# A change to a kernel

A Trainium2 kernel in raw Bass. Each change is traced through the code before it is run; then its result is given, and at the end why.

## The inputs

From the reference program:

~~~python
D_MODEL = 1024
BATCH = 1
SEQ = 256
DEPTH = 1
GRID_W = 64
CTX_LEN = 256
ATTN_WIDTH = 512
N_HEADS = 8
N_KV_HEADS = 2
HEAD_DIM = ATTN_WIDTH // N_HEADS
KV_REP = N_HEADS // N_KV_HEADS
KV_WIDTH = N_KV_HEADS * HEAD_DIM
CONV_WIDTH = D_MODEL - ATTN_WIDTH
CONV_HEADS = 8
CONV_K = 3
MIX_WIDTH = ATTN_WIDTH + CONV_WIDTH
IN_COLS = ATTN_WIDTH + 2 * KV_WIDTH + 3 * CONV_WIDTH
ROPE_THETA = 10000.0
ROPE_AXIS_DIM = HEAD_DIM // 2
ROPE_FREQS = ROPE_AXIS_DIM // 2
Q_BLOCK = 128
N_GROUPS = 4
EXPERTS_PER_GROUP = 8
N_EXPERTS = N_GROUPS * EXPERTS_PER_GROUP
TOP_K = 2
D_EXPERT = 768
MOE_BLOCK = 128
N_MOD = 6
EPS = 1e-6
CHUNK = 64
D_FF = 2816
FFN_RES_WEIGHT = 0.5
ADA_SUBLAYERS = 3
ADA_WIDTH = ADA_SUBLAYERS * 3 * D_MODEL
MLA_HEADS = 8
MLA_Q_RANK = 256
MLA_KV_RANK = 128
MLA_NOPE = 64
MLA_ROPE = 32
MLA_V = 64
CA_HEADS = 8
CA_HEAD_DIM = 64
CA_LEFT_CHUNKS = 8
CA_BAND = CA_LEFT_CHUNKS + 1
MAX_REL_DIST = 256
CA_WIDTH = CA_HEADS * CA_HEAD_DIM
NEG_INF = -1e30
def setup_inputs(seed=0):
    out = dict(first_inputs(seed))
    for name, value in second_inputs(seed + 1).items():
        if name != "x":
            out[name + "_2"] = value
    return out
def setup_inputs(seed=0):
    import zlib
    import numpy as np
    out = dict(_drawn_inputs(seed))
    spreads = {}
    factors = {'norm1_g': 4.949,
     'q_norm_g': 8.0,
     'k_norm_g': 8.0,
     'attn_out_g': 6.32,
     'conv_out_g': 8.0,
     'norm2_g': 4.715,
     'final_g': 2.836,
     'mla_q_norm_2': 8.0,
     'mla_kv_norm_2': 2.829,
     'rel_bias_2': 4.384,
     'ffn2_norm_2': 3.848}
    for name, (base, spread) in spreads.items():
        noise = np.random.default_rng([zlib.crc32(name.encode()), seed]).standard_normal(out[name].shape)
        drawn = base * np.exp(spread * noise) if base else spread * noise
        out[name] = __import__('jax').numpy.asarray(drawn.astype(out[name].dtype))
    for name, factor in factors.items():
        out[name] = (out[name] * factor).astype(out[name].dtype)
    return out
~~~

## The kernel

This version passes the check below. Parts that the changes do not touch are left out, as marked.

~~~python
import concourse.bass as bass
from concourse import mybir
from contextlib import ExitStack
F32 = mybir.dt.float32
F32R = mybir.dt.float32r
BF16 = mybir.dt.bfloat16
I32 = mybir.dt.int32
U32 = mybir.dt.uint32
ALU = mybir.AluOpType
ACT = mybir.ActivationFunctionType
AX_X = mybir.AxisListType.X
P = 128
T = 256
D = 1024
KD = D // P
EPS = 1e-6
N_GROUPS, GROUP_SIZE = 4, 8
N_EXPERTS = N_GROUPS * GROUP_SIZE
# ... lines 19 to 22 left out
D_FF = 2816
FF_CHUNK = 256
FF_LOOPS = (D_FF // FF_CHUNK - 1) // 2
# ... lines 26 to 35 left out
def const_offsets():
    at, out = 0, {}
    for name, width in CONST_COLS:
        out[name] = (at, width)
        at += width
    return out, at
# ... lines 42 to 63 left out
JOB = {name: j for j, name in enumerate(JOBS)}
assert len(JOB) == len(JOBS)
RING = 6
SLOT_W = 4096
# ... lines 68 to 75 left out
def ring_places():
    place, loads = {}, [0] * RING
    for part, items in (("pre", PRE), ("ada", [(f"ada{i}", f"row_ada{i}") for i in range(4)]), ("mid", MID)):
        for at, (name, _) in enumerate(items):
            s = at % RING
# ... lines 81 to 84 left out
            place[(part, name)] = (s, loads[s])
    return place
def mixed_blocks_kernel(nc, ins, out):
    C, n_const = const_offsets()
    PLACE = ring_places()
    with ExitStack() as ctx:
        def sb(name, shape, dt=F32):
            return ctx.enter_context(nc.sbuf_tensor(name, shape, dt))
        sems = {}
        def sem(name):
            if name not in sems:
                sems[name] = ctx.enter_context(nc.semaphore(name))
            return sems[name]
        consts = sb("consts", [P, n_const])
        rows_a = sb("rows_a", [N_ROWS_A, P])
        rows_b = sb("rows_b", [N_ROWS_B, P])
        cols_a = sb("cols_a", [P, N_ROWS_A])
        cols_b = sb("cols_b", [P, N_ROWS_B])
        xT = sb("xT", [P, KD, T])
        hT = sb("hT", [P, KD, T])
        squares = sb("squares", [P, KD, T])
# ... lines 106 to 111 stand in the diff
        warmed = sb("warmed", [1, 32])
        cond2 = sb("cond2", [P, KD])
        mod = sb("mod", [P, 6 * KD])
        mod_ctx = sb("mod_ctx", [P, 2 * KD])
        ada = sb("ada", [P, 9 * KD])
        gains = sb("gains", [P, 3 * KD])
        mod_acc = sb("mod_acc", [P, 2, 512])
        stats = sb("stats", [P, 3, 3, 16])
        router = sb("router", [P, KD, 36])
        route = sb("route", [P, 2, 168])
        picked = sb("picked", [P, 2, 40])
        picked_i = sb("picked_i", [P, 2, 8], U32)
        busiest = sb("busiest", [1, 1], I32)
        zeros = sb("zeros", [P, 512], BF16)
# ... lines 126 to 135 stand in the diff
            return w.rearrange("p (k g n) -> p k g n", k=KD, g=2)[:, :, :, half * P:(half + 1) * P]
        def ring(slot):
            return arena[:, slot * SLOT_W:(slot + 1) * SLOT_W]
        def ring_w(part, name):
            return ring(PLACE[(part, name)][0]).rearrange("p (k n) -> p k n", k=KD)
        EW = KD * D_EXPERT
        def expert_w(u):
            base = 3 * EW * u
            gate = arena[:, base:base + EW].rearrange("p (k n) -> p k n", k=KD)
            up = arena[:, base + EW:base + 2 * EW].rearrange("p (k n) -> p k n", k=KD)
            down = arena[:, base + 2 * EW:base + 3 * EW].rearrange("p (k n) -> p k n", k=6)
            return gate, up, down
        temp_at = [RING * SLOT_W]
        def temp(*shape):
            n = 1
            for s in shape:
                n *= s
            a = arena[:, temp_at[0]:temp_at[0] + n]
            temp_at[0] += n
            assert temp_at[0] <= ARENA
            if len(shape) == 1:
# ... lines 157 to 165 left out
        x_rows, ctx_rows = temp(2, D), temp(2, D)
# ... lines 167 to 175 left out
        temp_at[0] = RING * SLOT_W
# ... lines 177 to 199 left out
        ff_act = small[:, 512:1024].rearrange("p (b t) -> p b t", b=2)
        bank = [ctx.enter_context(nc.psum_tensor(f"bank{i}", [P, 512], F32)) for i in range(8)]
        bias_scratch = nc.dram_tensor("bias_scratch", (8, 512), F32, kind="Internal").ap()
        def K(name):
            at, width = C[name]
            return consts[:, at:at + width]
# ... lines 206 to 209 left out
        def job_bank(name):
            return bank[JOB[name] % 4]
# ... lines 212 to 250 left out
        def chunked(ap, lo, hi):
            return ap[:, lo:hi].rearrange("(k p) n -> p k n", p=P)
        @block.sync
        def _(sp):
            readers = {}
            def load(part, name, src, reader, width=512, k=KD):
                slot, use = PLACE[(part, name)]
                if slot in readers:
                    wait_item_read(sp, readers[slot])
                dst = ring(slot).rearrange("p (k n) -> p k n", k=k)[:, :, 0:width]
# ... lines 261 to 267 left out
            for name, reader in PRE:
                if name in win:
                    at, width = win[name]
                    load("pre", name, chunked(w_in, at, at + width), reader, width)
                elif name.startswith("w_out"):
                    at = 512 * int(name[-1])
                    load("pre", name, chunked(w_out, at, at + 512), reader)
                else:
                    at = seg[name] if name in seg else 512 * int(name[-1])
                    load("pre", name, chunked(w_mod, at, at + 512), reader)
# ... lines 278 to 284 left out
            def load_down(u, e):
                _, _, down = expert_w(u)
                sp.dma_start(down, w_down[bass.ds(e, 1)].rearrange("a (k p) n -> p (a k) n", p=P))\
# ... lines 288 to 303 left out
            with sp.Fori(1, N_EXPERTS // 2) as it:
# ... lines 305 to 308 left out
            with sp.If(most > SLOTS):
                with sp.Fori(1, PASSES) as ps:
                    with sp.Fori(0, N_EXPERTS // 2) as it:
                        for u in range(2):
                            load_expert(u, it * 2 + u, ps * N_EXPERTS + it * 2 + u - 1)
                sp.wait_ge(sem("gate_up_done"), PASSES * N_EXPERTS)
                sp.wait_ge(sem("down_done"), PASSES * N_EXPERTS)
            w_ada = ins["w_ada_2"][0]
            sp.wait_ge(sem("gate_up_done"), N_EXPERTS - 1)
            sp.wait_ge(sem("down_done"), N_EXPERTS - 1)
            for i in range(4):
                load("ada", f"ada{i}", chunked(w_ada, 512 * i, 512 * i + 512), f"row_ada{i}")
            def load_ff_in(slot, w, c, key):
                dst = ring(slot).rearrange("p (k g n) -> p k g n", k=KD, g=2)
# ... lines 323 to 325 left out
            def load_ff_out(slot, w, c, key):
                dst = ring(slot)[:, 0:2 * D].rearrange("p (k n) -> p k n", k=2)
                sp.dma_start(dst, w[bass.ds(c * FF_CHUNK, FF_CHUNK), :].rearrange("(k p) n -> p k n", p=P))\
                  .then_inc(sem(f"{key}_out_full{slot}"), 16)
            def load_ada(it, u, two_before=True):
                if two_before:
                    sp.wait_ge(sem("mod_acc_step"), it * 16 + 8 * (4 + u))
                sp.dma_start(ring(4 + u).rearrange("p (k n) -> p k n", k=KD),
                             w_ada[:, bass.ds(it * 1024 + (4 + u) * 512, 512)]
                             .rearrange("(k p) n -> p k n", p=P)).then_inc(sem(f"ada_full{4 + u}"), 16)
            def feed_forward(key, w_in_ff, w_out_ff, with_ada):
# ... lines 337 to 354 left out
                with sp.Fori(0, FF_LOOPS - 1) as it:
# ... lines 356 to 362 left out
                load_even(FF_LOOPS - 1)
# ... lines 364 to 370 left out
            for name, reader in MID:
# ... lines 372 to 374 left out
                elif name == "mla_up":
                    slot, _ = PLACE[("mid", name)]
                    wait_item_read(sp, readers[slot])
                    sp.dma_start(ring(slot)[:, 0:1536].rearrange("p (k n) -> p k n", k=2),
                                 ins["mla_w_uq_2"][0].rearrange("(k p) n -> p k n", p=P)).then_inc(sem("w_uq_full"), 16)
                    sp.dma_start(ring(slot)[:, 1536:2560], ins["mla_w_ukv_2"][0]).then_inc(sem("w_ukv_full"), 16)
                    readers[slot] = reader
                elif name.startswith("w_branch"):
                    load("mid", name, chunked(ins[name + "_2"][0], 0, D), reader, D, 4)
                elif name.startswith("w_out2"):
                    at = 512 * int(name[-1])
                    load("mid", name, chunked(ins["w_out_2"][0], at, at + 512), reader)
                else:
                    at, width = w2[name]
                    load("mid", name, chunked(w_in2, at, at + width), reader, width)
            feed_forward("ffn2", ins["ffn2_w_in_2"][0], ins["ffn2_w_out_2"][0], False)
            sp.wait_ge(sem("job_emptied"), len(JOBS))
# ... lines 392 to 394 left out
        def _(pool):
# ... lines 396 to 400 left out
            pool.wait_ge(sem("job_emptied"), JOB["z_u1"] + 1)
# ... lines 402 to 410 left out
            pool.wait_ge(sem("job_emptied"), JOB["bias_turn"] + 1)
            pool.dma_start(bias_scratch, bias_rows).then_inc(sem("bias_stored"), 16)
            pool.wait_ge(sem("bias_stored"), 16)
            pool.wait_ge(sem("ffn1_sum_done"), 1)
            for tile, first in ((bias_early, 129), (bias_late, 1)):
                src = bass.AP(bias_scratch.tensor, first, [[1, P], [512, 8], [1, tile.shape[2]]])
                pool.dma_start(tile, src).then_inc(sem("bias_loaded"), 16)
        @block.scalar
        def _(act):
# ... lines 420 to 425 left out
            def warm(function):
                act.wait_ge(sem("consts_loaded"), 16)
                nc.scalar.activation(warmed[0:1, n_warm[0]:n_warm[0] + 1], K("eps")[0:1, :], function)
                n_warm[0] += 1
            act.dma_start(consts[:, :], ins["shape_constants"]).then_inc(sem("consts_loaded"), 16)
# ... lines 431 to 441 left out
            act.wait_ge(sem("job_emptied"), 1)
            for i, name in enumerate(("c", "c_ctx")):
# ... lines 444 to 446 left out
            act.wait_ge(sem("job_emptied"), 2)
# ... lines 448 to 454 left out
            def norm_squares(key, src, dst, source, first, by):
                for i in range(KD // 2):
                    act.wait_ge(sem(source), first + by * i)
# ... lines 458 to 462 left out
            def head_root(key, jobs, dst):
                for i, job in enumerate(jobs):
# ... lines 465 to 472 left out
            def attention(key):
                index, instances, scale = ATTENTIONS[key]
                n = len(instances)
                for i in range(n + 2):
                    if i < n:
# ... lines 478 to 481 left out
                        nc.scalar.activation(probs[:, i % 2, 0:it["keys"]], bank[4 + i % 2][:, 0:it["keys"]], ACT.Exp,
                                             bias=stats[:, index, 0, i:i + 1], scale=scale,
                                             accum_out=stats[:, index, 1, i:i + 1]).then_inc(sem(f"{key}_exp"), 1)
                    if i >= 2:
# ... lines 486 to 488 left out
                        nc.scalar.activation(probsT[:, j % 2, 0:w], bank[6 + j % 2][:, 0:w], ACT.Copy)\
# ... lines 490 to 519 left out
            def expert_in(count):
                act.wait_ge(sem("gathered"), count)
                nc.scalar.activation(xeT, bank[4][:, :].rearrange("p (k s) -> p k s", k=KD), ACT.Copy)\
                  .then_inc(sem("xe_ready"), 1)
            def expert_steps(n, prep):
                act.wait_ge(sem("gate_up_done"), n)
                nc.scalar.activation(gate_act, bank[4][:, 0:HALF_E], ACT.Silu).then_inc(sem("gate_act_ready"), 1)
                act.wait_ge(sem("hidden_turned"), n)
                nc.scalar.activation(hiddenT, bank[5][:, 0:HALF_E].rearrange("p (c s) -> p c s", c=3), ACT.Copy)\
                  .then_inc(sem("hiddenT_ready"), 1)
                expert_in(prep)
                act.wait_ge(sem("down_done"), n)
                nc.scalar.activation(y_e, bank[6][:, :], ACT.Copy).then_inc(sem("y_ready"), 1)
            expert_in(1)
            with act.Fori(0, N_EXPERTS // 2) as it:
                for u in range(2):
                    expert_steps(it * 2 + u + 1, it * 2 + u + 2)
            act.wait_ge(sem("busiest_ready"), 1)
            most = act.value_load(busiest[0:1, 0:1], min_val=0, max_val=T)
            with act.If(most > SLOTS):
                with act.Fori(1, PASSES) as ps:
                    expert_in(ps * (N_EXPERTS + 1) + 1)
                    with act.Fori(0, N_EXPERTS // 2) as it:
                        for u in range(2):
                            expert_steps(ps * N_EXPERTS + it * 2 + u + 1, ps * (N_EXPERTS + 1) + it * 2 + u + 2)
            warm(ACT.Sqrt)
            norm_squares("fin1", xT, squares, "y_moe_read", 1, 1)
            norm_root("fin1", "sum_final", rstd[:, 0:T])
            def ff_round(key, slot, half, arrivals):
# ... lines 549 to 566 stand in the diff
            norm_shift("ffn1", ff_x_hi, ada, 0, hT)
            ff_round("ffn1", 2, 1, 32)
            warm(ACT.Silu)
            feed_forward("ffn1")
            warm(ACT.Sqrt)
            norm_squares("mix", xT, squares, "ffn1_sum_read", 1, 1)
            norm_root("mix", "sum_mix", rstd[:, 0:T])
            norm_shift("mix", hT, ada, 24)
            head_squares("lat", latT, squares[:, 0:3, :], "job_emptied", JOB["z_kv"] + 1)
            act.wait_ge(sem("job_emptied"), JOB["lat_sum"] + 1)
            nc.scalar.activation(rstd[:, :], rstd[:, :], ACT.Sqrt, bias=K("eps")).then_inc(sem("lat_root"), 1)
            for gate, job in ((gate_aT, "z_ga3"), (gate_bT, "z_gb3_2")):
# ... lines 579 to 585 stand in the diff
            norm_squares("ffn2", xT, squares, "job_emptied", JOB["out2_0"] + 1, 1)
            ff_round("ffn2", 2, 0, 32)
            norm_root("ffn2", "sum_ffn2", rstd[:, 0:T])
            norm_shift("ffn2", ff_x_hi, ada, 48, hT)
            ff_round("ffn2", 2, 1, 32)
            warm(ACT.Silu)
            feed_forward("ffn2")
            warm(ACT.Sqrt)
            norm_squares("last", xT, squares, "ffn2_sum_read", 1, 1)
            norm_root("last", "sum_last", rstd[:, 0:T])
        @block.tensor
        def _(pe):
            ident = K("ident")
            done_jobs = [0]
            def ring_arrived(part, name):
                slot, loads = PLACE[(part, name)]
                pe.wait_ge(sem(f"ring_full{slot}"), 16 * loads)
            def open_job(name):
                j = JOB[name]
                assert j == done_jobs[0], (name, JOBS[done_jobs[0]])
                if j >= 4:
                    pe.wait_ge(sem("job_emptied"), j - 3)
                return bank[j % 4]
# ... lines 609 to 618 left out
            def turn_job(name, pieces):
                b = open_job(name)
                for i, piece in enumerate(pieces):
# ... lines 622 to 630 left out
            def row_job(part, name, item, condition):
                b = open_job(name)
                ring_arrived(part, item)
                w = ring_w(part, item)
# ... lines 635 to 640 left out
                pe.wait_ge(sem("job_emptied"), JOB[row_name] + 1)
# ... lines 642 to 652 left out
            def linear_job(name, w, cols, src, by_chunk=None):
                b = open_job(name)
                for i, (lo, n) in enumerate(cols):
                    last = product(b[0:n, i * T:(i + 1) * T], [w[:, k, lo:lo + n] for k in range(w.shape[1])],
                                   [src[:, k, :] for k in range(w.shape[1])], by_chunk if i == 0 else None)
                close_job(last)
            pe.wait_ge(sem("consts_loaded"), 16)
# ... lines 660 to 701 left out
            for item, (name, col) in enumerate((("gb", "col_sh2a"), ("gc", "col_sh2b"), ("u", "col_sc2a"))):
# ... lines 703 to 715 left out
            for i, chunks in enumerate(((0, 2), (2, 4), (5, 6))):
# ... lines 717 to 719 left out
            def attention(key):
# ... lines 721 to 723 left out
                for i in range(n + 3):
                    if i < n:
# ... lines 726 to 728 left out
                        product(bank[4 + i % 2][:, 0:it["keys"]], it["q"], it["k"]).then_inc(sem(f"{key}_scores"), 1)
                    if 2 <= i <= n + 1:
# ... lines 731 to 734 left out
                        for b in range(instances[j]["keys"] // P):
                            last = pe.transpose(bank[6 + j % 2][:, b * P:(b + 1) * P], probs[:, j % 2, b * P:(b + 1) * P], ident)
# ... lines 737 to 783 left out
            pe.wait_ge(sem("job_emptied"), done_jobs[0])
            pe.wait_ge(sem("zeros_ready"), 1)
            for i in range(4):
                pe.matmul(bank[i][:, :], lhsT=zeros[:, 0:P], rhs=zeros[:, :], start=True, stop=False, skip_group_check=True)
            def prepare(count, selected):
# ... lines 789 to 791 left out
                for k in range(KD):
                    for tb in range(2):
                        pe.matmul(bank[4][:, k * SLOTS:(k + 1) * SLOTS], lhsT=h_rows[:, tb, k * P:(k + 1) * P],
                                  rhs=pick[:, tb, :], start=(tb == 0), stop=(tb == 1))
                for tb in range(2):
                    last = pe.transpose(bank[7][:, tb * P:(tb + 1) * P], pick_w[:, tb, :], ident)
                last.then_inc(sem("gathered"), 1)
            def combine(u):
                for c in range(4):
                    for half in range(2):
                        m = 4 * half + c
                        pe.matmul(bank[m // 2][:, (m % 2) * T:(m % 2 + 1) * T],
                                  lhsT=y_e[64 * half:64 * half + 64, c * P:(c + 1) * P],
                                  rhs=pick_wT[64 * half:64 * half + 64, u, :],
                                  start=False, stop=False, skip_group_check=True)
            def expert(u, n, prep, arrivals):
                gate, up, down = expert_w(u)
                pe.wait_ge(sem("xe_ready"), prep - 1)
                pe.wait_ge(sem(f"gate_full{u}"), arrivals)
                for w, b in ((gate, bank[4]), (up, bank[5])):
                    if b is bank[5]:
                        pe.wait_ge(sem(f"up_full{u}"), arrivals)
                    for k in range(KD):
                        for half in range(2):
                            last = pe.matmul(b[64 * half:64 * half + 64, 0:HALF_E], lhsT=xeT[:, k, :],
                                             rhs=w[:, k, half * HALF_E:(half + 1) * HALF_E],
                                             start=(k == 0), stop=(k == KD - 1))
                last.then_inc(sem("gate_up_done"), 1)
                pe.wait_ge(sem("y_ready"), n)
                combine(1 - u)
                pe.wait_ge(sem("hidden_ready"), n)
                for c in range(3):
                    last = pe.transpose(bank[5][:, c * P:(c + 1) * P], hidden[:, c * P:(c + 1) * P], ident)
                last.then_inc(sem("hidden_turned"), 1)
                prepare(prep, prep - 1)
                pe.wait_ge(sem("hiddenT_ready"), n)
                pe.wait_ge(sem(f"down_full{u}"), arrivals)
                for f in range(6):
                    for half in range(2):
                        last = pe.matmul(bank[6][64 * half:64 * half + 64, :],
                                         lhsT=hiddenT[:, f % 3, 64 * (f // 3):64 * (f // 3) + 64],
                                         rhs=down[:, f, half * 512:(half + 1) * 512], start=(f == 0), stop=(f == 5))
                last.then_inc(sem("down_done"), 1)
            prepare(1, None)
            with pe.Fori(0, N_EXPERTS // 2) as it:
                for u in range(2):
                    expert(u, it * 2 + u + 1, it * 2 + u + 2, it * 16 + 16)
            pe.wait_ge(sem("busiest_ready"), 1)
# ... lines 840 to 845 stand in the diff
                            expert(u, ps * N_EXPERTS + it * 2 + u + 1, ps * (N_EXPERTS + 1) + it * 2 + u + 2,
                                   ps * (8 * N_EXPERTS) + it * 16 + 16)
                pe.wait_ge(sem("y_ready"), PASSES * N_EXPERTS + 1)
            pe.wait_ge(sem("y_ready"), N_EXPERTS + 1)
            combine(1)
            for i in range(4):
                last = pe.matmul(bank[i][:, :], lhsT=zeros[:, 0:P], rhs=zeros[:, :], start=False, stop=True, skip_group_check=True)
            last.then_inc(sem("experts_done"), 1)
            pe.wait_ge(sem("y_moe_read"), 4)
            pe.wait_ge(sem("cond_ready"), 4)
            row_job("ada", "row_ada0", "ada0", cond_ada)
            sum_job("sum_final", "fin1", squares)
            for i in range(1, 4):
                row_job("ada", f"row_ada{i}", f"ada{i}", cond_ada)
                turn_row_job(f"col_ada{i - 1}", (i - 1) % 2, f"row_ada{i - 1}")
            turn_row_job("col_ada3", 1, "row_ada3")
            def feed_forward(key, ada_items):
                pe.wait_ge(sem("job_emptied"), done_jobs[0])
                def gate_up(s, slot, half, parity, act_read, first=False):
                    w_hi, w_lo = ff_half(ff_w_hi[slot], half), ff_half(ff_w_lo[slot], half)
                    pe.wait_ge(sem(f"{key}_w_lo"), s)
                    if act_read is not None:
                        pe.wait_ge(sem(f"{key}_act"), act_read)
                    for g in range(2):
                        for n, (w, x) in enumerate(((w_hi, "ready"), (w_lo, "ready"), (w_hi, "x_lo"))):
                            for k in range(KD):
                                if first and g == 0 and n != 1:
                                    pe.wait_ge(sem(f"{key}_{x}"), k + 1)
                                last = pe.matmul(bank[4 + parity][:, g * T:(g + 1) * T], lhsT=w[:, k, g, :],
# ... lines 875 to 889 stand in the diff
                    pe.wait_ge(sem("mod_acc_step"), it * 16 + 8 * (5 + u + 1))
                    for m in range(4):
                        last = pe.matmul(bank[6 + u][:, m:m + 1], lhsT=mod_acc[:, u, m * P:(m + 1) * P],
                                         rhs=K("ones")[:, 0:1], start=True, stop=True)
# ... lines 894 to 921 stand in the diff
                last.then_inc(sem(f"{key}_sum_done"), 1)
                pe.wait_ge(sem(f"{key}_sum_read"), 4)
            sum_job("sum_ffn1", "ffn1", squares)
            feed_forward("ffn1", True)
            sum_job("sum_mix", "mix", squares)
            ring_arrived("mid", "w2_lat")
            w = ring_w("mid", "w2_lat")
            linear_job("z_lat", w, [(0, P), (P, P)], hT, "mix_ready")
            linear_job("z_kv", w, [(256, P), (320, 96)], hT)
            for name, col, item in (("caq", "col_ada14", 15), ("cak", "col_ada15", 16)):
                ring_arrived("mid", f"w2_{name}")
                for i in range(2):
                    linear_job(f"z_{name}{i}", ring_w("mid", f"w2_{name}"), [(256 * i, P), (256 * i + P, P)], hT)
                col_job(col, item)
            ring_arrived("mid", "w2_cav")
            w = ring_w("mid", "w2_cav")
            for tb in range(2):
                b = open_job(f"z_cav{tb}")
                close_job(product(b[:, :], [hT[:, k, tb * P:(tb + 1) * P] for k in range(KD)], [w[:, k, :] for k in range(KD)]))
            b = open_job("lat_sum")
            pe.wait_ge(sem("lat_squares"), 1)
# ... lines 943 to 957 left out
            both = ring(PLACE[("mid", "mla_up")][0])
# ... lines 959 to 981 left out
            pe.wait_ge(sem("job_emptied"), done_jobs[0])
            for i in range(4):
                for ab, at in (("a", 0), ("b", 4)):
                    w = ring(PLACE[("mid", f"w_branch_{ab}")][0]).rearrange("p (k n) -> p k n", k=4)
                    linear_job(f"branch_{ab}{i}", w, [(256 * i, P), (256 * i + P, P)], squares[:, at:at + 4, :])
# ... lines 987 to 999 left out
        def _(dve):
# ... lines 1001 to 1005 left out
            def ring_arrived(part, name):
                slot, loads = PLACE[(part, name)]
# ... lines 1008 to 1013 left out
                instruction.then_inc(sem("job_emptied"), 1)
                emptied[0] += 1
            def job_done_here():
                dve.wait_ge(sem("job_emptied"), emptied[0])
            def mod_item(w, scalars, u, first):
                for k in range(KD):
                    if k == 0:
                        i = nc.vector.tensor_scalar(mod_acc[:, u, :], w[:, k, :], scalars[k], None, ALU.mult)
                    else:
                        dve.wait_ge(sem("mod_acc_step"), first + k)
# ... lines 1024 to 1028 left out
            def item(part, name):
                n = n_item[0]
                n_item[0] += 1
                ring_arrived(part, name)
                mod_item(ring_w(part, name), cond_1 if part == "pre" else cond_2, n % 2, 8 * n)
# ... lines 1034 to 1042 left out
                step(nc.vector.scalar_tensor_tensor(out=gains[:, s * KD:(s + 1) * KD], in0=scale, scalar=1.0, in1=g,
                                                    op0=ALU.add, op1=ALU.mult))
            def norm_root(key, job, stat):
                take_job(job)
                dve.wait_ge(sem(f"{key}_root"), 1)
                empty_job(nc.vector.reciprocal(stat, stat))
                job_done_here()
            def norm_scale(key, src, dst, stat):
                for k in range(KD):
                    nc.vector.scalar_tensor_tensor(out=dst[:, k, :], in0=src[:, k, :], scalar=gain(key, k), in1=stat,
                                                   op0=ALU.mult, op1=ALU.mult).then_inc(sem(f"{key}_scaled"), 1)
            def norm_gain(key, name, col, stat):
                for k in range(KD):
                    nc.vector.scalar_tensor_tensor(out=xT[:, k, :], in0=xT[:, k, :], scalar=col(name, k), in1=stat,
                                                   op0=ALU.mult, op1=ALU.mult).then_inc(sem(f"{key}_ready"), 1)
            def copy_rows(job, u):
                take_job(job)
                empty_job(nc.vector.tensor_copy(mod_acc[:, u, :], job_bank(job)[:, :]))
            def row_col(name, dst, bias):
                b = take_job(name)[:, 0:8].rearrange("p (m c) -> p m c", c=2)
                empty_job(nc.vector.tensor_tensor(dst, b[:, :, 0], bias, ALU.add))
# ... lines 1064 to 1070 stand in the diff
            step(nc.vector.memset(places[:, :, 32:33], -1.0))
            for name, cols in (("rows_a", cols_a), ("rows_b", cols_b)):
                b = take_job(name)
                empty_job(nc.vector.tensor_copy(cols[:, :], b[:, 0:cols.shape[1]]))
            for what, dst in (("x", xT[:, :, :]), ("ctx", ctxT)):
                for i in range(4):
                    take_job(f"{what}_turn{i}")
                    empty_job(nc.vector.tensor_copy(dst[:, 2 * i:2 * i + 2, :], job_wide(f"{what}_turn{i}")))
            norm_root("n1", "sum_x", rstd[:, 0:T])
            norm_root("c1", "sum_ctx", rstd[:, T:2 * T])
            copy_rows("modrow0", 0)
            for i in range(4):
                if i < 3:
                    copy_rows(f"modrow{i + 1}", (i + 1) % 2)
                b = take_job(f"mod{i}")[:, 0:8].rearrange("p (m c) -> p m c", c=2)
                bias = cols_a[:, 4 * i:4 * i + 4]
                nc.vector.tensor_tensor(mod[:, 4 * i:4 * i + 4], b[:, :, 0], bias, ALU.add)
                empty_job(nc.vector.tensor_tensor(mod_ctx[:, 4 * i:4 * i + 4], b[:, :, 1], bias, ALU.add))
            job_done_here()
            g1 = cols_a[:, 48:56]
            make_gain("n1", g1, mod[:, 8:16])
            make_gain("c1", g1, mod_ctx[:, 8:16])
# ... lines 1093 to 1095 left out
            dve.wait_ge(sem("consts_loaded"), 16)
# ... lines 1097 to 1101 left out
            for i, part in enumerate((PI_A, PI_B, PI_C)):
                step(nc.vector.scalar_tensor_tensor(out=arg, in0=near, scalar=-part, in1=pos if i == 0 else arg,
# ... lines 1104 to 1147 left out
            for lo, hi, name in ((0, 4, "q_norm_g"), (4, 6, "k_norm_g")):
                i = nc.vector.scalar_tensor_tensor(out=qk[:, lo:hi, :], in0=qk[:, lo:hi, :], scalar=col_a(name),
                                                   in1=qk_tmp[:, lo:hi, :], op0=ALU.mult, op1=ALU.mult)
# ... lines 1151 to 1156 left out
            for i, (lo, hi) in enumerate(((0, 2), (2, 4), (5, 6))):
                b = take_job(f"qk_rot{i}")[:, 0:(hi - lo) * T].rearrange("p (a t) -> p a t", t=T)
                cos, sin = tables(K("axial_cos"), K("axial_sin"), hi - lo)
                empty_job(nc.vector.tensor_tensor(qk_tmp[:, lo:hi, :], b, sin, ALU.mult))
                step(nc.vector.tensor_tensor(qk[:, lo:hi, :], qk[:, lo:hi, :], cos, ALU.mult))
                i = nc.vector.tensor_tensor(qk[:, lo:hi, :], qk[:, lo:hi, :], qk_tmp[:, lo:hi, :], ALU.add)
            i.then_inc(sem("rope1_ready"), 1)
            def attention(key):
                index, instances, scale = ATTENTIONS[key]
                n = len(instances)
                for i in range(n + 4):
                    if i < n:
                        w = instances[i]["keys"]
                        scores = bank[4 + i % 2]
# ... lines 1171 to 1202 left out
            def residual_job(name, i, gate, at):
                take_job(name)
                for c in range(2):
                    k = 2 * i + c
                    ins_ = nc.vector.scalar_tensor_tensor(out=xT[:, k, :], in0=job_wide(name)[:, c, :],
                                                          scalar=gate[:, at + k:at + k + 1], in1=xT[:, k, :],
# ... lines 1209 to 1276 left out
                    nc.vector.tensor_scalar(pick[:, tb, :], K("slot")[:, 0:SLOTS], place, None, ALU.is_equal)
                    i = nc.vector.tensor_scalar(pick_w[:, tb, :], K("slot"), place, weights[:, tb, bass.ds(e, 1)],
                                                ALU.is_equal, ALU.mult)
                i.then_inc(sem("selected"), 1)
            def take_turned(u, count):
                dve.wait_ge(sem("gathered"), count)
                nc.vector.tensor_copy(pick_wT[:, u, :], bank[7][:, 0:T]).then_inc(sem("pick_wT_ready"), 1)
            def expert(u, e, n, prep):
                select(e + 1, prep, prep - 1)
                dve.wait_ge(sem("gate_act_ready"), n)
                nc.vector.tensor_tensor(hidden, gate_act, bank[5][:, 0:HALF_E], ALU.mult).then_inc(sem("hidden_ready"), 1)
# ... lines 1288 to 1292 left out
            with dve.Fori(0, N_EXPERTS // 2) as it:
                for u in range(2):
                    expert(u, it * 2 + u, it * 2 + u + 1, it * 2 + u + 2)
            most = dve.value_load(busiest[0:1, 0:1], min_val=0, max_val=T)
            with dve.If(most > SLOTS):
                with dve.Fori(1, PASSES) as ps:
                    nc.vector.tensor_scalar(places, places, -float(SLOTS), None, ALU.add).then_inc(sem("places_moved"), 1)
                    dve.wait_ge(sem("places_moved"), ps)
                    select(0, None, ps * (N_EXPERTS + 1))
                    take_turned(0, ps * (N_EXPERTS + 1) + 1)
                    with dve.Fori(0, N_EXPERTS // 2) as it:
                        for u in range(2):
                            expert(u, it * 2 + u, ps * N_EXPERTS + it * 2 + u + 1, ps * (N_EXPERTS + 1) + it * 2 + u + 2)
            def residual_sum(done, read, gate, at):
                dve.wait_ge(sem(done), 1)
                for k in range(KD):
                    i = nc.vector.scalar_tensor_tensor(out=xT[:, k, :], in0=bank[k // 2][:, (k % 2) * T:(k % 2 + 1) * T],
                                                       scalar=gate[:, at + k:at + k + 1], in1=xT[:, k, :],
                                                       op0=ALU.mult, op1=ALU.add)
                    if k % 2 == 1:
                        i.then_inc(sem(read), 1)
                dve.wait_ge(sem(read), 4)
            residual_sum("experts_done", "y_moe_read", mod, 40)
            def ff_rest(key, s, slot, half):
# ... lines 1317 to 1322 stand in the diff
                    nc.vector.scalar_tensor_tensor(out=ff_x_lo[:, k, :], in0=hT[:, k, :],
                                                   scalar=ada[:, shift_at + k:shift_at + k + 1], in1=ff_x_hi[:, k, :],
                                                   op0=ALU.add, op1=ALU.subtract).then_inc(sem(f"{key}_x_lo"), 1)
            copy_rows("row_ada0", 0)
            norm_root("fin1", "sum_final", rstd[:, 0:T])
            norm_gain("fin1", "final_g", col_a, rstd[:, 0:T])
            for i in range(4):
                if i < 3:
                    copy_rows(f"row_ada{i + 1}", (i + 1) % 2)
                row_col(f"col_ada{i}", ada[:, 4 * i:4 * i + 4], cols_b[:, 4 * i:4 * i + 4])
            job_done_here()
            make_gain("ffn1", cols_b[:, 72:80], ada[:, 8:16])
            dve.wait_ge(sem("fin1_ready"), KD)
            ff_rest("ffn1", 1, 2, 0)
            norm_root("ffn1", "sum_ffn1", rstd[:, 0:T])
            norm_scale("ffn1", xT, hT, rstd[:, 0:T])
            ff_x_rest("ffn1", 0)
            ff_rest("ffn1", 2, 2, 1)
            def feed_forward(key, with_ada, gate_at):
                def act(s, parity):
# ... lines 1343 to 1353 stand in the diff
                            mod_item(ring(4 + u).rearrange("p (k n) -> p k n", k=KD), cond_2, u, it * 16 + 8 * (5 + u))
                        elif with_ada:
                            u = j // 2
                            dve.wait_ge(sem("ada_col_ready"), it * 2 + u + 1)
                            at = it * 8 + 16 + 4 * u
# ... lines 1359 to 1369 stand in the diff
            norm_scale("mix", xT, hT, rstd[:, 0:T])
            take_job("z_lat")
            empty_job(nc.vector.tensor_copy(latT[:, 0:2, :], job_wide("z_lat")))
            b = take_job("z_kv")
            nc.vector.tensor_copy(latT[:, 2, :], b[:, 0:T])
            empty_job(nc.vector.tensor_copy(squares[0:96, 3, :], b[0:96, T:2 * T]))
            item("mid", "ada14")
            for i in range(2):
                take_job(f"z_caq{i}")
                empty_job(nc.vector.tensor_scalar(ca_q[:, 2 * i:2 * i + 2, :], job_wide(f"z_caq{i}"), 0.125, None, ALU.mult))
            ada_col("col_ada14", 14)
            item("mid", "ada15")
            for i in range(2):
                take_job(f"z_cak{i}")
                empty_job(nc.vector.tensor_copy(ca_k[:, 2 * i:2 * i + 2, :], job_wide(f"z_cak{i}")))
            ada_col("col_ada15", 15)
            item("mid", "ada16")
            for i in range(2):
                take_job(f"z_cav{i}")
                empty_job(nc.vector.tensor_copy(ca_v[:, i, :], job_bank(f"z_cav{i}")[:, :]))
            b = take_job("lat_sum")
# ... lines 1391 to 1437 left out
            for i in range(4):
                pair = slice(2 * i, 2 * i + 2)
# ... lines 1440 to 1466 left out
def shape_constants():
# ... lines 1468 to 1470 left out
    def put(name, value):
        at, n = offsets[name]
        out[:, at:at + n] = value
# ... lines 1474 to 1476 left out
    put("mean", 1.0 / D)
# ... lines 1478 to 1481 left out
    first = (i % 32) < 16
    rot = np.zeros((P, P))
    rot[i[first] + 16, i[first]] = -1.0
    rot[i[~first] - 16, i[~first]] = 1.0
    put("rot_axial", rot)
    half = np.zeros((P, P))
    half[64:96, 64:96] = rot[64:96, 64:96]
    put("rot_half", half)
    put("slot", np.tile(np.arange(SLOTS), 2)[None, :])
    put("expert_id", np.arange(N_EXPERTS)[None, :])
# ... lines 1492 to 1501 left out
def kernel(**inputs):
# ... lines 1503 to 1523 left out
    out = nc.dram_tensor("out_0_dram", (1, T, D), _mybir.dt.float32, kind="ExternalOutput").ap()
# ... lines 1525 to 1527 left out
~~~

## The check

Each version is built for the chip and then run in the instruction-level simulator with its race detector on. The run must end, and the outputs must be finite and agree with the reference within bounds. A version can fail by a data race, a semaphore race, a deadlock, NaN or inf, wrong values, a read of memory that it has not written, or a refusal by the build. The simulator fills memory that was never written with NaN and refuses most reads of bytes that still belong to an earlier tile. The race detector takes semaphore waits and drains, with what follows from them, as order. Queue order serves between TensorE's matmuls and transposes, except in the row-tile case below; on another engine it does not order a compute instruction's write after an earlier compute instruction's read, whatever the distance. It also counts as data races, when nothing orders them, two engines on one PSUM bank and 32-partition quadrant, reads included; two matmuls from different row tiles of one tiling mode into one bank and quadrant; and two Pool instructions in which different Q7 cores both read or both write the same 16 partitions, the cores being counted from each operand's start partition. A wait on an engine's compute instruction covers its earlier compute instructions. Most reads of SBUF or PSUM bytes last written under another tensor's name are refused, padding included.

## Change 1, to the kernel above

~~~diff
--- before.py
+++ after.py
@@ -106,6 +106,7 @@
         mixT = sb("mixT", [P, KD, T])
         h_rows = sb("h_rows", [P, 2, D])
         rstd = sb("rstd", [P, 2 * T])
+        small_at = nc.sbuf_base
         small = sb("small", [P, 2048])
         cond = sb("cond", [P, KD, 32])
         cond_ada = sb("cond_ada", [P, KD, 32])
@@ -126,10 +127,14 @@
         ARENA = 9 * SLOT_W
         arena_at = nc.sbuf_base
         arena = sb("arena", [P, ARENA])
-        def rounded(name, at, size):
-            return nc.alloc_sbuf_tensor_at(name, [P, size], F32R, offset=arena_at + 4 * at).ap()
+        def rounded(name, at, size, base=arena_at):
+            return nc.alloc_sbuf_tensor_at(name, [P, size], F32R, offset=base + 4 * at).ap()
         ff_w_lo = {slot: rounded(f"ff_w_lo{slot}", slot * SLOT_W, SLOT_W) for slot in (0, 2)}
         ff_w_hi = {slot: rounded(f"ff_w_hi{slot}", (RING + slot // 2) * SLOT_W, SLOT_W) for slot in (0, 2)}
+        ff_out_lo = {slot: rounded(f"ff_out_lo{slot}", slot * SLOT_W, 2 * D) for slot in (1, 3)}
+        ff_out_hi = {slot: rounded(f"ff_out_hi{slot}", slot * SLOT_W + 2 * D, 2 * D) for slot in (1, 3)}
+        ff_act_hi, ff_act_lo = (rounded(f"ff_act_{part}", at, 2 * T, small_at).rearrange("p (b t) -> p b t", b=2)
+                                for part, at in (("hi", 1024), ("lo", 1536)))
         ff_x_hi = rounded("ff_x_hi", 8 * SLOT_W, KD * T).rearrange("p (k t) -> p k t", k=KD)
         ff_x_lo = rounded("ff_x_lo", 8 * SLOT_W + KD * T, KD * T).rearrange("p (k t) -> p k t", k=KD)
         def ff_half(w, half):
@@ -549,18 +554,32 @@
                 act.wait_ge(sem(f"{key}_in_full{slot}"), arrivals)
                 nc.scalar.activation(ff_half(ff_w_hi[slot], half), ff_half(ring(slot), half), ACT.Copy)\
                   .then_inc(sem(f"{key}_w_hi"), 1)
+            def ff_round_out(key, slot, half, arrivals):
+                act.wait_ge(sem(f"{key}_out_full{slot}"), arrivals)
+                nc.scalar.activation(ff_out_hi[slot][:, half * D:(half + 1) * D], ring(slot)[:, half * D:(half + 1) * D],
+                                     ACT.Copy).then_inc(sem(f"{key}_out_hi"), 1)
             def feed_forward(key):
                 def silu(s, parity):
                     act.wait_ge(sem(f"{key}_gate_up_done"), s)
                     nc.scalar.activation(silu_g[:, parity, :], bank[4 + parity][:, 0:T], ACT.Silu)\
                       .then_inc(sem(f"{key}_silu"), 1)
+                def round_act(s, parity):
+                    act.wait_ge(sem(f"{key}_act"), s)
+                    nc.scalar.activation(ff_act_hi[:, parity, :], ff_act[:, parity, :], ACT.Copy)\
+                      .then_inc(sem(f"{key}_act_hi"), 1)
+                ff_round_out(key, 3, 0, 16)
                 silu(1, 0)
+                round_act(1, 0)
+                ff_round_out(key, 3, 1, 16)
                 with act.Fori(0, FF_LOOPS) as it:
                     for j in range(4):
                         slot = 2 * (j // 2)
                         ff_round(key, slot, j % 2, it * 32 + 32 * (1 + j // 2))
                         silu(it * 4 + j + 2, (j + 1) % 2)
+                        round_act(it * 4 + j + 2, (j + 1) % 2)
+                        ff_round_out(key, slot + 1, j % 2, it * 16 + 16 * (1 + j // 2))
                 silu(4 * FF_LOOPS + 2, 1)
+                round_act(4 * FF_LOOPS + 2, 1)
             norm_squares("ffn1", xT, squares, "fin1_ready", 2, 2)
             ff_round("ffn1", 2, 0, 32)
             norm_root("ffn1", "sum_ffn1", rstd[:, 0:T])
@@ -579,7 +598,6 @@
                 act.wait_ge(sem("job_emptied"), JOB[job] + 1)
                 nc.scalar.activation(gate, gate, ACT.Sigmoid).then_inc(sem("gates_ready"), 1)
             warm(ACT.Exp)
-            act.wait_ge(sem("bias_stored"), 16)
             attention("mla")
             attention("ca")
             warm(ACT.Sqrt)
@@ -840,6 +858,7 @@
             most = pe.value_load(busiest[0:1, 0:1], min_val=0, max_val=T)
             with pe.If(most > SLOTS):
                 with pe.Fori(1, PASSES) as ps:
+                    pe.wait_ge(sem("xe_ready"), ps * (N_EXPERTS + 1))
                     prepare(ps * (N_EXPERTS + 1) + 1, ps * (N_EXPERTS + 1))
                     with pe.Fori(0, N_EXPERTS // 2) as it:
                         for u in range(2):
@@ -875,15 +894,18 @@
                                                  rhs=(ff_x_hi if x == "ready" else ff_x_lo)[:, k, :],
                                                  start=(n == 0 and k == 0), stop=(n == 2 and k == KD - 1))
                     last.then_inc(sem(f"{key}_gate_up_done"), 1)
-                def down(s, slot, half, parity, arrivals, first=False):
-                    w = ring(slot)[:, 0:2 * D].rearrange("p (k n) -> p k n", k=2)
-                    if half == 0:
-                        pe.wait_ge(sem(f"{key}_out_full{slot}"), arrivals)
-                    pe.wait_ge(sem(f"{key}_act"), s)
-                    for m in range(KD):
-                        last = pe.matmul(bank[m // 2][:, (m % 2) * T:(m % 2 + 1) * T], lhsT=w[:, half, m * P:(m + 1) * P],
-                                         rhs=ff_act[:, parity, :], start=(first and m % 2 == 0), stop=False,
-                                         skip_group_check=True)
+                def down(s, slot, half, parity, first=False):
+                    pe.wait_ge(sem(f"{key}_out_lo"), s)
+                    for n, (w, x) in enumerate(((ff_out_hi, ff_act_hi), (ff_out_lo, ff_act_hi), (ff_out_hi, ff_act_lo))):
+                        if n == 0:
+                            pe.wait_ge(sem(f"{key}_act_hi"), s)
+                        elif n == 2:
+                            pe.wait_ge(sem(f"{key}_act_lo"), s)
+                        for m in range(KD):
+                            last = pe.matmul(bank[m // 2][:, (m % 2) * T:(m % 2 + 1) * T],
+                                             lhsT=w[slot][:, half * D + m * P:half * D + (m + 1) * P],
+                                             rhs=x[:, parity, :], start=(first and n == 0 and m % 2 == 0), stop=False,
+                                             skip_group_check=True)
                     last.then_inc(sem(f"{key}_down_done"), 1)
                     return last
                 def ada_columns(it, u):
@@ -894,28 +916,28 @@
                     last.then_inc(sem("ada_col_ready"), 1)
                 gate_up(1, 2, 0, 0, None, first=True)
                 gate_up(2, 2, 1, 1, None)
-                down(1, 3, 0, 0, 16, first=True)
+                down(1, 3, 0, 0, first=True)
                 with pe.Fori(0, FF_LOOPS) as it:
                     for j in range(4):
                         s = it * 4 + j + 3
                         slot = 2 * (j // 2)
                         if j == 0:
                             gate_up(s, 0, 0, 0, s - 2)
-                            down(s - 1, 3, 1, 1, None)
+                            down(s - 1, 3, 1, 1)
                         elif j == 1:
                             gate_up(s, 0, 1, 1, s - 2)
                             if ada_items:
                                 ada_columns(it, 0)
-                            down(s - 1, 1, 0, 0, it * 16 + 16)
+                            down(s - 1, 1, 0, 0)
                         elif j == 2:
                             gate_up(s, 2, 0, 0, s - 2)
-                            down(s - 1, 1, 1, 1, None)
+                            down(s - 1, 1, 1, 1)
                         else:
                             gate_up(s, 2, 1, 1, s - 2)
                             if ada_items:
                                 ada_columns(it, 1)
-                            down(s - 1, 3, 0, 0, it * 16 + 32)
-                down(4 * FF_LOOPS + 2, 3, 1, 1, None)
+                            down(s - 1, 3, 0, 0)
+                down(4 * FF_LOOPS + 2, 3, 1, 1)
                 for i in range(4):
                     last = pe.matmul(bank[i][:, :], lhsT=zeros[:, 0:P], rhs=zeros[:, :], start=False, stop=True,
                                      skip_group_check=True)
@@ -1064,7 +1086,6 @@
             nc.vector.memset(zeros[:, :], 0.0).then_inc(sem("zeros_ready"), 1)
             nc.vector.memset(cond[:, :, :], 0.0)
             nc.vector.memset(cond_ada[:, :, :], 0.0).then_inc(sem("cond_zeroed"), 1)
-            dve.wait_ge(sem("consts_loaded"), 16)
             for c in (0, T + 1):
                 nc.vector.memset(conv_in[:, :, c:c + 1], 0.0)
             nc.vector.memset(weights[:, :, 32:33], 0.0)
@@ -1317,6 +1338,11 @@
                 dve.wait_ge(sem(f"{key}_w_hi"), s)
                 nc.vector.tensor_tensor(ff_half(ff_w_lo[slot], half), ff_half(ring(slot), half), ff_half(ff_w_hi[slot], half),
                                         ALU.subtract).then_inc(sem(f"{key}_w_lo"), 1)
+            def ff_out_rest(key, s, slot, half):
+                dve.wait_ge(sem(f"{key}_out_hi"), s)
+                part = slice(half * D, (half + 1) * D)
+                nc.vector.tensor_tensor(ff_out_lo[slot][:, part], ring(slot)[:, part], ff_out_hi[slot][:, part], ALU.subtract)\
+                  .then_inc(sem(f"{key}_out_lo"), 1)
             def ff_x_rest(key, shift_at):
                 for k in range(KD):
                     dve.wait_ge(sem(f"{key}_ready"), k + 1)
@@ -1343,11 +1369,20 @@
                     dve.wait_ge(sem(f"{key}_silu"), s)
                     nc.vector.tensor_tensor(ff_act[:, parity, :], silu_g[:, parity, :], bank[4 + parity][:, T:2 * T],
                                             ALU.mult).then_inc(sem(f"{key}_act"), 1)
+                def act_rest(s, parity):
+                    dve.wait_ge(sem(f"{key}_act_hi"), s)
+                    nc.vector.tensor_tensor(ff_act_lo[:, parity, :], ff_act[:, parity, :], ff_act_hi[:, parity, :],
+                                            ALU.subtract).then_inc(sem(f"{key}_act_lo"), 1)
+                ff_out_rest(key, 1, 3, 0)
                 act(1, 0)
+                act_rest(1, 0)
+                ff_out_rest(key, 2, 3, 1)
                 with dve.Fori(0, FF_LOOPS) as it:
                     for j in range(4):
                         ff_rest(key, it * 4 + j + 3, 2 * (j // 2), j % 2)
                         act(it * 4 + j + 2, (j + 1) % 2)
+                        act_rest(it * 4 + j + 2, (j + 1) % 2)
+                        ff_out_rest(key, it * 4 + j + 3, 2 * (j // 2) + 1, j % 2)
                         if with_ada and j % 2 == 0:
                             u = j // 2
                             dve.wait_ge(sem(f"ada_full{4 + u}"), it * 16 + 16)
@@ -1359,11 +1394,13 @@
                             nc.vector.tensor_tensor(ada[:, bass.ds(at, 4)], bank[6 + u][:, 0:4], cols_b[:, bass.ds(at, 4)],
                                                     ALU.add).then_inc(sem("ada_col_read"), 1)
                 act(4 * FF_LOOPS + 2, 1)
+                act_rest(4 * FF_LOOPS + 2, 1)
                 if with_ada:
                     n_item[0] += 2 * FF_LOOPS
                     dve.wait_ge(sem("ada_col_read"), 2 * FF_LOOPS)
                 step(nc.vector.tensor_scalar(half_gate[:, :], ada[:, gate_at:gate_at + KD], 0.5, None, ALU.mult))
                 residual_sum(f"{key}_sum_done", f"{key}_sum_read", half_gate, 0)
+            dve.wait_ge(sem("bias_stored"), 16)
             feed_forward("ffn1", True, 16)
             make_gain("mix", cols_b[:, 80:88], ada[:, 32:40])
             norm_root("mix", "sum_mix", rstd[:, 0:T])
~~~

### Trace

1. Hunks, in order.
- `small_at = nc.sbuf_base` is taken just before `small` ([P, 2048]).
- `rounded` gains `base`. New F32R names: `ff_out_lo{1,3}` on ring columns 0:2048, `ff_out_hi{1,3}` on ring columns 2048:4096, `ff_act_hi` on `small` 1024:1536, `ff_act_lo` on 1536:2048.
- ScalarE: `ff_round_out` and `round_act`, with semaphores `out_hi` and `act_hi`; `act.wait_ge(sem("bias_stored"), 16)` goes.
- TensorE: an `xe_ready` wait in the overflow branch; `down` becomes three passes over banks 0-3.
- VectorE: one `consts_loaded` wait goes; `ff_out_rest` and `act_rest` come, with `out_lo` and `act_lo`; a `bias_stored` wait stands before `feed_forward("ffn1")`.

2. Layout. Slot 3 starts at column 12288; lo takes 12288:14336 and hi takes 14336:16384, exactly the slot. `small` has 2048 columns and lo ends at 2048. These are addressed views, so the arena does not grow. The generator yields two views for two names. All new operands are SBUF; Copy and subtract write F32R as `ff_round` and `ff_rest` do, and both matmul operands are F32R.

3. Ownership of names. The DMA writes `ring(slot)[:, 0:2 * D]` under the arena. ScalarE reads that and writes `ff_out_hi`; VectorE reads arena bytes and `ff_out_hi`, then writes `ff_out_lo` over the same columns. Does half 0's write spoil half 1's arena read? Half 0 covers columns 0:1024, half 1 covers 1024:2048. They are disjoint. PE reads only `ff_out_hi` and `ff_out_lo`, each written first. `ff_act_hi` and `ff_act_lo` are written by ScalarE and VectorE before PE reads them, under the same names.

4. Counts. FF_LOOPS = (11 - 1) // 2 = 5. Out steps: 1 and 2 before the loop, then `it * 4 + j + 3`: 3 to 6 at it=0, 11 to 14 at it=2, 19 to 22 at it=4. ScalarE increments `out_hi` in that order, and VectorE waits for the same numbers. Act steps: 1, then `it * 4 + j + 2` = 2 to 21, then 22. PE's `down` takes 1, then `s - 1` = 2 to 21, then 22. All agree.

5. Arrivals. Slot 3 is awaited at 16 for steps 1 and 2; in the loop slot 1 is awaited at `it * 16 + 16` and slot 3 at `it * 16 + 32`. At it=4 this is 80 and 96, so five and six loads, eleven chunks in all. The removed PE waits had the same values. VectorE reads the ring after `out_hi`, which ScalarE raised after the full count.

6. Reuse of slots 1 and 3. Can a new load or a new `ff_out_hi` write overtake a reader? `down` waits `out_lo` s, which follows ScalarE's and VectorE's reads, and PE's last read raises `down_done`. The SP waits before reloads are left out, but the former `down` read both halves of the same slot and raised the same semaphore after them. The new reads lie before the same increment. ScalarE's next hi write waits for the new load's arrival, so it follows too. The later full-slot load of a mid item meets the same end point.

7. `ff_act` reuse. VectorE writes parity p at step s, and again at s+2. ScalarE's read is covered by VectorE's `act_hi` wait. VectorE's own read in `act_rest(s)` needs more than queue order. `act(s+2)` waits `silu` s+2, which waits `gate_up_done` s+2. PE's order is gate_up 1, gate_up 2, down 1, gate_up 3, down 2, gate_up 4; thus `down(s)` stands before `gate_up(s+2)`, and it waits `act_lo` s. The read is ordered by waits. The read after write inside one step is also ordered: `act` to ScalarE, then `act_hi` back.

8. `ff_act_hi` and `ff_act_lo` reuse. `round_act(s+2)` waits `act` s+2, which lies behind `gate_up_done` s+2 and so behind `down(s)`; matmuls complete in program order, as the Trainium skill states for TensorE. `act_rest(s)` is an earlier VectorE instruction than `act(s+2)`, so that wait covers it. `act_rest(s+2)` comes after `act_hi` s+2, hence after PE's read of the old lo.

9. Deadlock in the first trips. ScalarE: out 1, silu 1, round 1, out 2, w 3, silu 2, round 2, out 3. VectorE: out 1, act 1, rest 1, out 2, w 3, act 2, rest 2, out 3. PE's down 1 needs `out_lo`, `act_hi` and `act_lo` at 1; gate_up 3 needs w 3 and act 1; down 2 needs step 2 of each. None asks for something queued later. At j=1, `ada_columns(0, 0)` needs the mod item which VectorE issues at j=0 after out 3; VectorE's `ada_col_ready` wait at j=1 comes after w 4, which frees gate_up 4.

10. Does earlier dependence on out loads close a cycle through SP? With 0-based chunk k, gate_up 2k+2 now needs out chunk k, because w for that step queues behind out 2k+1. A reuse of an in slot for chunk k+2 needs gate_up 2k+2, so only out chunk k, which belongs two chunks earlier. An out load for chunk k needs down 2k-2, which stands before gate_up 2k. The issue order in SP's feed-forward is left out; an order that takes the in and out loads chunk by chunk closes no cycle among them. At the end, act 22, rest 22 and down 22 follow without further loads.

11. PSUM. With `first`, only n=0 and even m start. The Trainium skill's PSUM page says such a matmul clears the written-bits of the whole bank over the written quadrants; odd m then overwrites columns 256:512, and n=1 and n=2 add. All 128 partitions are covered. The sum hi·hi + lo·hi + hi·lo leaves only lo·lo out, a small residue. Banks 4 and 5 keep their `act` guard.

12. `bias_stored`. Presumably `bias_rows` shares `small`; its placement is left out. Old ScalarE protection before `attention("mla")` is now met earlier: VectorE waits before `act(1)`, ScalarE's first `ff_act_hi` write waits `act` 1, and mla's Exp is later on the same ScalarE program, after these waits. Can VectorE hang there? `bias_turn` must be emptied before. Its PE and VectorE lines are left out; none is printed from the experts to `lat_sum`. Pool waits `ffn1_sum_done` only after `bias_stored`, a wait that would be idle if the job came after ffn1. That points to an earlier job, though no printed line proves it.

13. `consts_loaded`. The following memsets touch `conv_in`, `weights` and `places`, no constant. VectorE then takes jobs whose PE side waited `consts_loaded`, and a direct wait still stands before the `PI_A` code. The removal loses no order.

14. `xe_ready` in the overflow branch. `expert_in(1)` plus 32 steps give 33; at ps=1 PE waits 33. Each pass adds 1 + 32, so ps=2 waits 66 and finds 66. ScalarE's last `expert_in(33)` needs only `gathered` 33 from PE's last expert. No cycle; bank 4 is guarded before `prepare` rewrites it.

15. Other users of `small` 1024:2048 are left out in the view list; only `bias_rows` shows a sign of living into ffn1, and step 12 orders it. Eight new semaphores are added, against the 256 on the core, of which some are reserved.

16. Weighing. No fault was found. The riskiest new access is VectorE's rewrite of `ff_act` after its own read; it is closed by `down`'s `pe.wait_ge(sem(f"{key}_act_lo"), s)` ahead of `gate_up(s+2)`. The remaining risk is the unseen place of `bias_turn` and other users of `small`. The forecast is a pass.

Verdict before the run: it passes the check (chance of passing: 85 in 100).

### Result

The version passed the check.

## Why change 1 passed

A near version failed with a data race:

~~~text
RaceCondition: Single-core race (core 0)
WRITE(ff_act_lo_58) without proper synchronization with prior op READ(small) that updates bias_stored to 16, but this WRITE only waited on bias_stored >= 0. The prior op is SDMA packets on SWDGE queue 0 (qPoolDynamic) engines 0,1,2,3,4,5,6,7 (#0 on engine 0).
Prior Instruction I-431 :  PL DMACopy wait:S[job_emptied]>=67 out=[dt.float32@bias_scratch_set:[[512, 8], [1, 512]]] in=[dt.float32@small_set+1536:[[2048, 8], [1, 512]]] queue=qPoolDynamic mode=Copy oob_is_err=True cce_op=AluOpType.bypass single_packet=False ant_dge_precooked=False  update:S[bias_stored]+=16
[cut]
~~~

From that version to this one:

~~~diff
--- before.py
+++ after.py
@@ -599,5 +599,4 @@
                 nc.scalar.activation(gate, gate, ACT.Sigmoid).then_inc(sem("gates_ready"), 1)
             warm(ACT.Exp)
-            act.wait_ge(sem("bias_stored"), 16)
             attention("mla")
             attention("ca")
@@ -1402,4 +1401,5 @@
                 step(nc.vector.tensor_scalar(half_gate[:, :], ada[:, gate_at:gate_at + KD], 0.5, None, ALU.mult))
                 residual_sum(f"{key}_sum_done", f"{key}_sum_read", half_gate, 0)
+            dve.wait_ge(sem("bias_stored"), 16)
             feed_forward("ffn1", True, 16)
             make_gain("mix", cols_b[:, 80:88], ada[:, 32:40])
~~~

The easiest place to break is the new view `ff_act_lo`, columns 1536 to 2047 of `small`. The message shows Pool's DMA I-431 reading `small_set+1536` over 512 columns of 8 partitions, so `bias_rows` lies under those columns.

In the near version the wait that the diff removes, ScalarE's `act.wait_ge(sem("bias_stored"), 16)`, stood after `feed_forward("ffn1")` and before `attention("mla")`. VectorE's subtract in `act_rest` writes `ff_act_lo` during ffn1, so it "only waited on bias_stored >= 0".

This version puts `dve.wait_ge(sem("bias_stored"), 16)` ahead of `feed_forward("ffn1", True, 16)`. It precedes every `act_rest` on VectorE. ScalarE's attention is covered too: `round_act` waits `act`, which VectorE issues after that wait.

The deciding rule comes from the message and a skill page: an engine's write over bytes that a DMA reads must be ordered after that DMA's completion, here by a wait on its semaphore `bias_stored`. The Trainium skill's DMA page says only the full 16 means all data has landed.

In the kernel before the change `ff_act` took columns 512 to 1023, so ffn1's writes of `ff_act` did not touch those columns; the later ScalarE wait stood before attention, whose `small` views, if any, are left out.

On a chip. No chip run of this version is shown, and a pass in the simulator leaves that open.

The trace in hindsight. The forecast was right. Step 12 decided it: "VectorE waits before `act(1)`". One step is false in a detail that does not bear on the result: step 10's "gate_up 2k+2 now needs out chunk k" fails at k = 0, since `ff_round("ffn1", 2, 1, 32)` and `ff_rest("ffn1", 2, 2, 1)` stand before `feed_forward`, so w 2 comes ahead of out 1; one dependence fewer closes no cycle. Step 12 rested on a guess, "Presumably `bias_rows` shares `small`", and on an inferred early place for `bias_turn`; the message confirms the first, and the pass shows that the wait does not hang. Step 12 followed the wait to `ff_act_hi`, while the bytes at stake are those of `ff_act_lo`. Step 16 ranked the `ff_act` rewrite as riskiest, above this one. Steps 6 and 10 leaned on SP's left-out feed-forward waits and step 15 on left-out views; the simulator reports no fault there.

To carry over. When a new view is laid over a scratch buffer, find any DMA that still reads those bytes and check that the engine making the first new write is ordered after that DMA's completion, for example by a wait, its own or through another engine's wait, on that DMA's full completion count. A wait that once protected a later user may stand too late.
